# A change to a kernel

A Trainium2 kernel in raw Bass. Each change is traced through the code before it is run; then its result is given, and at the end why.

## The inputs

From the reference program:

~~~python
D_MODEL = 1024
BATCH = 1
SEQ = 256
DEPTH = 2
CHUNK = 64
Q_BLOCK = 128
HEAD_DIM = 64
A_HEADS = 8
A_KV_HEADS = 2
A_WINDOW = 128
A_WINDOW_CHUNKS = A_WINDOW // CHUNK
B_HEADS = 8
FORGET_BIAS_INIT = 2.0
C_HEADS = D_MODEL // (2 * HEAD_DIM)
A_Q = A_HEADS * HEAD_DIM
A_KV = A_KV_HEADS * HEAD_DIM
B_W = B_HEADS * HEAD_DIM
EVEN_IN = A_Q + 2 * A_KV + 3 * B_W + B_HEADS
EVEN_MIX = A_Q + B_W
C_QK = 2 * C_HEADS * HEAD_DIM
C_V = C_HEADS * 2 * HEAD_DIM
ODD_IN = 2 * C_QK + C_V
D_FF = 2816
N_EXPERTS = 8
TOP_K = 2
D_FF_EXPERT = 3584
MOE_BLOCK = 256
N_EVEN = (DEPTH + 1) // 2
N_ODD = DEPTH // 2
ALPHA = (2.0 * DEPTH) ** 0.25
BETA = (8.0 * DEPTH) ** -0.25
LN_EPS = 1e-5
RMS_EPS = 1e-5
NEG_INF = -1e30
kernel_name = "hybrid_swa_fox_diffattn_moe_deepnorm"
_drawn_inputs = setup_inputs
def setup_inputs(seed: int = 0) -> dict:
    key = jax.random.key(seed)
    ks = iter(jax.random.split(key, 32))
    def nrm(shape, scale):
        return scale * jax.random.normal(next(ks), shape, jnp.float32)
    D = D_MODEL
    return {
        "x": nrm((BATCH, SEQ, D), 1.0),
        "e_w_in": nrm((N_EVEN, D, EVEN_IN), D ** -0.5),
        "e_b_forget": FORGET_BIAS_INIT + nrm((N_EVEN, B_HEADS), 0.1),
        "e_sinks": nrm((N_EVEN, A_HEADS), 0.5),
        "e_w_out": nrm((N_EVEN, EVEN_MIX, D), BETA * EVEN_MIX ** -0.5),
        "e_ln1_g": 1.0 + nrm((N_EVEN, D), 0.02),
        "e_ln1_b": nrm((N_EVEN, D), 0.02),
        "e_w_gate": nrm((N_EVEN, D, D_FF), D ** -0.5),
        "e_w_up": nrm((N_EVEN, D, D_FF), D ** -0.5),
        "e_w_down": nrm((N_EVEN, D_FF, D), BETA * D_FF ** -0.5),
        "e_ln2_g": 1.0 + nrm((N_EVEN, D), 0.02),
        "e_ln2_b": nrm((N_EVEN, D), 0.02),
        "o_w_in": nrm((N_ODD, D, ODD_IN), D ** -0.5),
        "o_lambda_q1": nrm((N_ODD, HEAD_DIM), 0.1),
        "o_lambda_k1": nrm((N_ODD, HEAD_DIM), 0.1),
        "o_lambda_q2": nrm((N_ODD, HEAD_DIM), 0.1),
        "o_lambda_k2": nrm((N_ODD, HEAD_DIM), 0.1),
        "o_subln_g": 1.0 + nrm((N_ODD, 2 * HEAD_DIM), 0.02),
        "o_w_out": nrm((N_ODD, C_V, D), BETA * C_V ** -0.5),
        "o_ln1_g": 1.0 + nrm((N_ODD, D), 0.02),
        "o_ln1_b": nrm((N_ODD, D), 0.02),
        "o_w_router": nrm((N_ODD, D, N_EXPERTS), D ** -0.5),
        "o_w_gate": nrm((N_ODD, N_EXPERTS, D, D_FF_EXPERT), D ** -0.5),
        "o_w_up": nrm((N_ODD, N_EXPERTS, D, D_FF_EXPERT), D ** -0.5),
        "o_w_down": nrm((N_ODD, N_EXPERTS, D_FF_EXPERT, D), BETA * D_FF_EXPERT ** -0.5),
        "o_ln2_g": 1.0 + nrm((N_ODD, D), 0.02),
        "o_ln2_b": nrm((N_ODD, D), 0.02),
    }
def setup_inputs(seed=0):
    import zlib
    import numpy as np
    out = dict(_drawn_inputs(seed))
    spreads = {}
    factors = {'e_b_forget': 64.0,
     'e_sinks': 8.0,
     'o_lambda_q1': 3.264,
     'o_lambda_k1': 5.007,
     'o_lambda_q2': 3.233,
     'o_lambda_k2': 4.407,
     'o_subln_g': 7.521,
     'o_ln2_g': 7.793,
     'o_ln2_b': 7.844}
    for name, (base, spread) in spreads.items():
        noise = np.random.default_rng([zlib.crc32(name.encode()), seed]).standard_normal(out[name].shape)
        drawn = base * np.exp(spread * noise) if base else spread * noise
        out[name] = __import__('jax').numpy.asarray(drawn.astype(out[name].dtype))
    for name, factor in factors.items():
        out[name] = (out[name] * factor).astype(out[name].dtype)
    return out
~~~

## The kernel

This version passes the check below. Parts that the changes do not touch are left out, as marked.

~~~python
from contextlib import ExitStack
import numpy as np
import concourse.bass as bass
from concourse import mybir
ALU = mybir.AluOpType
ACT = mybir.ActivationFunctionType
AX_X = mybir.AxisListType.X
F32 = mybir.dt.float32
F32R = mybir.dt.float32r
I32 = mybir.dt.int32
P = 128
D = 1024
TOK = 256
TB = TOK // P
KT = D // P
CHUNK = 64
DH = 64
HEADS = 8
A_Q, A_KV, B_W = 512, 128, 512
# ... lines 20 to 25 left out
BIG = 3.0e38
UNIT = 2048
FC = D_FF // 256
EC = D_FFE // 512
U_IN_E, U_OUT, U_FFN, U_IN_O = 10, 4, 3 * FC, 12
K_OUT_E = U_IN_E
K_FFN = K_OUT_E + U_OUT
K_IN_O = K_FFN + U_FFN
K_OUT_O = K_IN_O + U_IN_O
# ... lines 35 to 51 left out
        EXP_ORDER += [("down", _c - 1, 0), ("down", _c - 1, 1)]
EXP_ORDER += [("down", EC - 1, 0), ("down", EC - 1, 1)]
C_ID, C_TRI, C_QS, C_IOTA, C_REV, C_END = 0, 128, 384, 388, 516, 524
# ... lines 55 to 61 stand in the diff
def slope(h):
    return 2.0 ** (-(h + 1))
# ... lines 64 to 70 left out
def trunk(nc, x_in, w_dense, w_moe, cst, bias_cst, vec_rows, sinks, b_forget, lam_rows, subln, w_router, out):
    with ExitStack() as ctx:
        def sb(name, shape, dt=F32):
            return ctx.enter_context(nc.sbuf_tensor(name, shape, dt))
        def sem(name):
            return ctx.enter_context(nc.semaphore(name))
# ... lines 77 to 80 left out
        acc = sb("acc", [P, TB, D])
# ... lines 82 to 85 left out
        htmp = sb("htmp", [P, 512])
        work = sb("work", [P, 1536])
        con = sb("con", [P, C_END])
        wrh = sb("wrh", [P, KT, N_EXP], F32R)
        wrl = sb("wrl", [P, KT, N_EXP], F32R)
        mx = sb("mx", [P, 2, 8])
        negm = sb("negm", [P, 2, 8])
        sm = sb("sm", [P, 2, 8])
        den = sb("den", [P, 2, 8])
# ... lines 95 to 100 stand in the diff
        std = sb("std", [P, 2, 8])
        eps = sb("eps", [P, 1])
        lam = sb("lam", [P, 4])
# ... lines 104 to 118 stand in the diff
        vo = extra[:, 4096:6144].rearrange("p (t n) -> p t n", t=TB)
        S = [extra[:, 6144 + 2048 * i:8192 + 2048 * i].rearrange("p (h n) -> p h n", h=8) for i in range(2)]
        PT = [extra[:, 10240 + 2048 * i:12288 + 2048 * i].rearrange("p (k n) -> p k n", k=2) for i in range(2)]
        gb_extra = extra[:, 12288:14336].rearrange("p (i n) -> p i n", i=2)
        gb_last = raw[:, 0:2048].rearrange("p (i n) -> p i n", i=2)
        bias = work[:, 0:B_END]
# ... lines 125 to 131 stand in the diff
        rt = [htmp[:, 16 * i:16 * i + 16].rearrange("p (t n) -> p t n", t=TB) for i in range(16)]
        r1 = [htmp[:, 256 + 2 * i:258 + 2 * i] for i in range(8)]
        ident = con[:, C_ID:C_ID + 128]
        tri = con[:, C_TRI:C_TRI + 128]
        ones = con[:, C_TRI + 128:C_TRI + 256]
        iota = con[:, C_IOTA:C_IOTA + 128]
        revidx = con[:, C_REV:C_REV + 8]
        ps = [ctx.enter_context(nc.psum_tensor(f"ps{i}", [P, 512], F32)) for i in range(8)]
        loaded = [sem(f"loaded{i}") for i in range(SLOTS)]
        c_in = sem("consts_in")
        x_in_s = sem("x_in")
        small_in = sem("small_in")
        gb_in = sem("gain_bias_in")
        hi_rdy = sem("hi_ready")
        lo_rdy = sem("lo_ready")
        w_used = sem("w_used")
        src_rdy = sem("src_ready")
# ... lines 149 to 151 left out
        in_ev = sem("proj_evacuated")
        s_ps = sem("scores_in_psum")
        s_max = sem("scores_biased")
        neg_rdy = sem("negmax_ready")
        e_rdy = sem("exp_ready")
        snk_exp = sem("sink_exp_ready")
        tr_ps = sem("probs_t_in_psum")
        pt_ev = sem("probs_t_ready")
        o_ps = sem("attn_out_in_psum")
        o_ev = sem("attn_out_ready")
# ... lines 162 to 168 stand in the diff
        std_rdy = sem("std_ready")
        f_ps = sem("ffn_in_psum")
# ... lines 171 to 196 left out
        sc_ps = sem("scattered_in_psum")
        sc_acc = sem("scattered_added")
# ... lines 199 to 204 stand in the diff
        def unit(t, j):
            return t[:, j % SPLIT_AHEAD, :]
# ... lines 207 to 216 left out
        def _(sp):
# ... lines 218 to 249 left out
            for tb in range(TB):
                sp.wait_ge(src_rdy, 9 + tb)
                sp.dma_start(out[0, tb * P:(tb + 1) * P, :], x[:, tb, :]).then_inc(stored, 16)
# ... lines 253 to 264 stand in the diff
                pool.wait_ge(s, v)
                pool.dma_start(gb_extra, vec_rows[n].partition_broadcast(P)).then_inc(gb_in, 16)
# ... lines 267 to 272 left out
            pool.dma_start(gb_last, vec_rows[3].partition_broadcast(P)).then_inc(gb_in, 16)
        @block.tensor
        def _(pe):
            mm = pe.matmul
# ... lines 277 to 280 left out
            def turn(t, banks=(0, 1, 2, 3)):
                src = acc if t in (1, 4) else x
                for tb in range(TB):
# ... lines 284 to 290 left out
                    for half in range(2):
                        for i in range(4):
                            kt = 4 * half + i
# ... lines 294 to 298 left out
            def to_rows(k, bank):
                h, l = as_cols(whi, k), as_cols(wlo, k)
                for b in range(2):
                    for kt in range(KT):
                        c = slice(b * P, b * P + P)
                        r = three(ps[bank][:, b * TOK:(b + 1) * TOK], h[:, kt, c], l[:, kt, c],
                                  xth[:, kt, :], xtl[:, kt, :], kt == 0, kt == KT - 1)
                return r
            def to_cols(k, bank, n):
                h, l = as_cols(whi, k), as_cols(wlo, k)
                for tb in range(TB):
                    for kt in range(KT):
                        t = slice(tb * P, tb * P + P)
# ... lines 312 to 404 stand in the diff
                    for tb in range(TB):
                        for n in range(2):
                            c = slice(n * 512, n * 512 + 512)
                            r = three(yb(tb, n)[:, :], lh(r2, tb), ll(r2, tb), h[:, r2, c], l[:, r2, c],
                                      i == 0 and r2 == 0, i == n_rows - 1 and r2 == 1)
                r.then_inc(w_used, 1)
            def out_proj(k0):
                for i in range(U_OUT):
                    pe.wait_ge(lo_rdy, k0 + i + 1)
                    mix_rows(k0 + i, i, U_OUT,
# ... lines 415 to 421 stand in the diff
            turn(2)
            for i, (what, c) in enumerate(FFN_ORDER):
                k = K_FFN + i
                pe.wait_ge(lo_rdy, k + 1)
                if what == "down":
                    pe.wait_ge(f_lo, c + 1)
                    mix_rows(k, c, FC,
                             lambda r2, tb: hth[:, r2 * TOK + tb * P:r2 * TOK + (tb + 1) * P],
                             lambda r2, tb: htl[:, r2 * TOK + tb * P:r2 * TOK + (tb + 1) * P])
                else:
                    if what == "gate" and c >= 2:
                        pe.wait_ge(f_h, c - 1)
# ... lines 434 to 440 stand in the diff
            turn(5)
            pe.wait_ge(wr_l, 1)
            for kt in range(KT):
# ... lines 444 to 458 left out
            def gather(n):
                pe.wait_ge(oh_rdy, n + 1)
                for kt in range(KT):
                    bank = ps[1 if kt < 4 else 3]
# ... lines 463 to 535 left out
        def _(act):
            A = act.activation
            def hi(wait, used, j, slot):
                act.wait_ge(loaded[slot], wait)
                if used is not None:
                    act.wait_ge(w_used, used)
                A(unit(whi, j), raw[:, slot * UNIT:(slot + 1) * UNIT], ACT.Copy).then_inc(hi_rdy, 1)
# ... lines 543 to 545 left out
            def turned(t, banks=(0, 1, 2, 3)):
                for i in range(4):
                    tb, half = divmod(i, 2)
# ... lines 549 to 557 stand in the diff
                for h in range(8):
                    A(S[g % 2][:, h, 0:nk], S[g % 2][:, h, 0:nk], ACT.Exp, bias=negm[:, g % 2, h:h + 1],
# ... lines 560 to 618 stand in the diff
            split(1)
            split(2)
            act.wait_ge(small_in, 7 * 16)
            A(wrh[:, :, :], wr_raw, ACT.Copy).then_inc(wr_h, 1)
            act.wait_ge(lam_v, 1)
            A(lam[:, 0:2], lam[:, 0:2], ACT.Exp).then_inc(lam_s, 1)
            for k in range(N_DENSE):
# ... lines 626 to 641 stand in the diff
                    if what == "up":
                        act.wait_ge(w_used, k + 1)
                        if c:
                            act.wait_ge(f_lo, c)
                        A(htmp[:, :], ps[c % 2][:, :], ACT.Silu).then_inc(f_silu, 1)
                        if c == 0:
                            act.wait_ge(f_h, 1)
                            A(hth[:, :], htmp[:, :], ACT.Copy).then_inc(f_hi, 1)
                    if what == "down" and c < FC - 1:
                        act.wait_ge(w_used, k + 1)
# ... lines 652 to 667 stand in the diff
            act.wait_ge(flag_rdy, 1)
            A(y, iota.unsqueeze(1).to_broadcast([P, 8, P]), ACT.Copy, scale=0.0).then_inc(ye_rdy, 1)
            A(ohot_t, con[:, 0:256], ACT.Copy, scale=0.0).then_inc(oht_rdy, 1)
# ... lines 671 to 675 left out
            def expert(e):
                for j, (what, c, half) in enumerate(EXP_ORDER):
# ... lines 678 to 692 left out
                    if j == PER_EXP - 1:
                        act.wait_ge(w_used, e * PER_EXP + (N_DENSE + j + 1))
# ... lines 695 to 702 left out
            with act.If(more > 0):
                with act.Fori(N_EXP, 2 * N_EXP) as e:
# ... lines 705 to 712 stand in the diff
            def link(r):
                chained[0] += 1
                r.then_inc(dve_self, 1)
                dve.wait_ge(dve_self, chained[0])
            def lo(count, j, slot):
                dve.wait_ge(hi_rdy, count)
                dve.tensor_tensor(unit(wlo, j), raw[:, slot * UNIT:(slot + 1) * UNIT],
                                  unit(whi, j).bitcast(F32), ALU.subtract).then_inc(lo_rdy, 1)
            def split(k):
                lo(k + 1, k, dense_slot(k)[0])
            def turned(t, banks=(0, 1, 2, 3)):
                for i in range(4):
                    tb, half = divmod(i, 2)
                    part = (slice(None), slice(4 * half, 4 * half + 4), slice(tb * P, (tb + 1) * P))
                    dve.wait_ge(xth_rdy, 4 * t + i + 1)
                    dve.tensor_tensor(xtl[part], ps[banks[i]][:, :].rearrange("p (k n) -> p k n", k=4),
                                      xth[part].bitcast(F32), ALU.subtract).then_inc(xtl_rdy, 1)
# ... lines 730 to 736 stand in the diff
                    dve.wait_ge(s_ps, 4 * g + i // 2 + 1)
# ... lines 738 to 745 stand in the diff
                                                  in1=snk[:, 1, :], op0=ALU.mult, op1=ALU.min))
                    dve.tensor_tensor(den[:, g % 2, :], snk[:, 0, :], negm[:, g % 2, :], ALU.add).then_inc(neg_rdy, 1)
                else:
                    dve.tensor_scalar(negm[:, g % 2, :], mx[:, g % 2, :], -1.0, None, ALU.mult).then_inc(neg_rdy, 1)
            def head_out(g):
                kind, qblk, mp = GROUPS[g]
                r8 = rec[:, g % 2, :]
                dve.wait_ge(e_rdy, 8 * g + 8)
                if kind == "A":
                    dve.wait_ge(snk_exp, g + 1)
                    link(dve.tensor_tensor(sm[:, g % 2, :], sm[:, g % 2, :], den[:, g % 2, :], ALU.add))
                link(dve.reciprocal(r8, sm[:, g % 2, :]))
                if kind == "C" and mp == 1:
                    link(dve.tensor_scalar(r8, r8, lam[:, 3:4], None, ALU.mult))
                dve.wait_ge(o_ps, g + 1)
# ... lines 761 to 773 stand in the diff
                        if half == 0:
                            link(r)
                    else:
                        t = htmp[:, :].rearrange("p (h n) -> p h n", h=4)
                        link(dve.tensor_tensor(t, p4, rb, ALU.mult))
                        r = dve.tensor_tensor(o, o, t, ALU.add)
                        if half == 0:
                            link(r)
                r.then_inc(o_ev, 1)
                dve.wait_ge(o_ev, g + 1)
            def head_norm(qblk):
                for half in range(2):
                    o = acc[:, qblk, half * 512:(half + 1) * 512]
                    link(dve.tensor_tensor(htmp[:, :], o, o, ALU.mult))
                    r = dve.reduce_sum(var[:, qblk, 4 * half:4 * half + 4],
                                       htmp[:, :].rearrange("p (h n) -> p h n", h=4), axis=AX_X)
                    if half == 0:
                        link(r)
                r.then_inc(var_rdy, 1)
            def head_norm_end(qblk):
                dve.wait_ge(std_rdy, 5 + qblk)
                link(dve.reciprocal(std[:, qblk, :], std[:, qblk, :]))
# ... lines 796 to 811 stand in the diff
                for tb in range(TB):
                    for h in range(2):
                        c = slice(h * 512, h * 512 + 512)
                        if units is not None:
# ... lines 816 to 831 stand in the diff
            turned(0)
            split(1)
            split(2)
            dve.wait_ge(small_in, 7 * 16)
            dve.wait_ge(wr_h, 1)
            dve.tensor_tensor(wrl[:, :, :], wr_raw, wrh[:, :, :].bitcast(F32), ALU.subtract).then_inc(wr_l, 1)
# ... lines 838 to 844 stand in the diff
            link(dve.tensor_scalar(lam[:, 3:4], lam[:, 2:3], -LAMBDA_INIT, None, ALU.add))
# ... lines 846 to 853 stand in the diff
                    dve.scalar_tensor_tensor(out=fz[:, 2, :], in0=fz[:, 1, :], scalar=-1.0, in1=fz[:, 1, :],
                                             op0=ALU.mult, op1=ALU.max).then_inc(fg_v, 1)
                    dve.wait_ge(fg_s, 1)
                    dve.tensor_scalar(fz[:, 3, :], fz[:, 2, :], 1.0, None, ALU.add).then_inc(fg_v, 1)
                    dve.wait_ge(fg_v, 2)
# ... lines 859 to 863 left out
                    link(dve.tensor_tensor(fz[:, 7, :], fz[:, 4, :], fz[:, 5, :], ALU.add))
                    dve.tensor_scalar(fz[:, 8, :], fz[:, 1, :], 0.0, None, ALU.min).then_inc(fg_v, 1)
# ... lines 866 to 871 stand in the diff
                    norm(0, 0, gb_extra, K_FFN)
                    turned(2)
                if K_FFN <= k < K_IN_O:
                    what, c = FFN_ORDER[k - K_FFN]
                    if what == "up":
                        dve.wait_ge(f_silu, c + 1)
                        dve.tensor_tensor(htmp[:, :], htmp[:, :], ps[2 + c % 2][:, :], ALU.mult).then_inc(f_h, 1)
# ... lines 879 to 1002 left out
def col_units(w):
    n = w.shape[1] // 256
    return w.reshape(KT, P, n, 256).transpose(2, 1, 0, 3).reshape(n, P, UNIT)
def row_units(w):
    n = w.shape[0] // 256
    return w.reshape(n, 2, P, D).transpose(0, 2, 1, 3).reshape(n, P, UNIT)
def dense_stream(e_w_in, e_w_out, e_w_gate, e_w_up, e_w_down, o_w_in, o_w_out):
    w = e_w_in
# ... lines 1011 to 1024 stand in the diff
        for j, (what, c, half) in enumerate(EXP_ORDER):
            if what == "down":
                r = c * 512 + half * 256
# ... lines 1028 to 1034 left out
def kernel(**inputs):
# ... lines 1036 to 1038 left out
    cst, bias_cst = constants()
# ... lines 1040 to 1062 left out
~~~

## The check

Each version is built for the chip and then run in the instruction-level simulator with its race detector on. The run must end, and the outputs must be finite and agree with the reference within bounds. A version can fail by a data race, a semaphore race, a deadlock, NaN or inf, wrong values, a read of memory that it has not written, or a refusal by the build. The simulator fills memory that was never written with NaN and refuses most reads of bytes that still belong to an earlier tile. The race detector takes semaphore waits and drains, with what follows from them, as order. Queue order serves between TensorE's matmuls and transposes, except in the row-tile case below; on another engine it does not order a compute instruction's write after an earlier compute instruction's read, whatever the distance. It also counts as data races, when nothing orders them, two engines on one PSUM bank and 32-partition quadrant, reads included; two matmuls from different row tiles of one tiling mode into one bank and quadrant; and two Pool instructions in which different Q7 cores both read or both write the same 16 partitions, the cores being counted from each operand's start partition. A wait on an engine's compute instruction covers its earlier compute instructions. Most reads of SBUF or PSUM bytes last written under another tensor's name are refused, padding included.

## Change 1, to the kernel above

~~~diff
--- before.py
+++ after.py
@@ -55,7 +55,7 @@
 BIAS_W = 384
 B_A, B_B, B_C, B_END = 0, 384, 768, 1152
 GROUPS = [("A", 0, 0), ("A", 1, 0), ("B", 0, 0), ("B", 1, 0),
-          ("C", 0, 0), ("C", 0, 1), ("C", 1, 0), ("C", 1, 1)]
+          ("C", 0, 0), ("C", 1, 0), ("C", 0, 1), ("C", 1, 1)]
 TR_BEFORE = [0]
 for _g in GROUPS:
     TR_BEFORE.append(TR_BEFORE[-1] + 2 * (_g[1] + 1))
@@ -95,6 +95,8 @@
         rec = sb("rec", [P, 2, 8])
         snk = sb("snk", [P, 3, 8])
         logf = sb("logf", [P, TB, 8])
+        cumtok = sb("cumtok", [P, TB, 8])
+        biasb = sb("biasb", [P, 8, BIAS_W])
         stats = sb("stats", [P, TB, 2, 6])
         mv = sb("mv", [P, TB, 2])
         var = sb("var", [P, 2, 8])
@@ -104,15 +106,13 @@
         posm = sb("posm", [P, TB, 17])
         gates = sb("gates", [P, TB, 17])
         flag = sb("flag", [1, 1], I32)
-        lgt = sb("lgt", [8, TOK])
+        lgt = biasb[0:8, 0, 0:TOK]
         extra = raw[:, DENSE_SLOTS * UNIT:]
         qa = extra[:, 0:1024].rearrange("p (b t) -> p b t", t=TOK)
         ka = extra[:, 1024:1536].rearrange("p (b t) -> p b t", t=TOK)
         qb = extra[:, 1536:2560].rearrange("p (b t) -> p b t", t=TOK)
         kb = extra[:, 2560:3584].rearrange("p (b t) -> p b t", t=TOK)
         ve = extra[:, 3584:4864].rearrange("p (t n) -> p t n", t=TB)
-        cumt = extra[:, 4864:5120]
-        ncumt = extra[:, 5120:5376]
         fz = extra[:, 5376:5520].rearrange("p (i n) -> p i n", n=16)
         qo = extra[:, 0:2048].rearrange("p (b t) -> p b t", t=TOK)
         ko = extra[:, 2048:4096].rearrange("p (b t) -> p b t", t=TOK)
@@ -125,7 +125,7 @@
         wr_raw = work[:, B_END:B_END + 64].rearrange("p (k n) -> p k n", n=8)
         sub_g = work[:, B_END + 64:B_END + 192]
         lam_in = work[:, B_END + 192:B_END + 384].rearrange("p (i n) -> p i n", n=DH)
-        lam_in2 = sb("lam_in2", [P, DH])
+        lam_in2 = biasb[:, 0, 0:DH]
         y = work[:, 0:1024]
         ohot = work[:, 1024:1280].rearrange("p (t s) -> p t s", t=TB)
         ohot_t = work[:, 1280:1536]
@@ -162,7 +162,7 @@
         fg_v = sem("forget_vector")
         fg_s = sem("forget_scalar")
         cum_ps = sem("cum_in_psum")
-        cum_rdy = sem("cum_ready")
+        bb_rdy = sem("b_bias_ready")
         lam_v = sem("lambda_sums")
         lam_s = sem("lambda_exps")
         var_rdy = sem("var_ready")
@@ -199,6 +199,9 @@
         dve_self = sem("vector_chain")
         act_self = sem("scalar_chain")
         stored = sem("stored")
+        OUT_BANKS = [(0,), (1,), (6,), (7,), (0, 1), (2, 3), (6, 7), (6, 7)]
+        def prob_banks(g):
+            return (6, 7) if g % 4 < 2 else (4, 5)
         SCORE_ORDER = (0, 2, 1, 3, 4, 6, 5, 7)
         def score_at(h):
             return ps[2 * (h % 2) + h // 4], (h // 2 % 2) * 256
@@ -253,12 +256,11 @@
             sp.wait_ge(stored, 32)
         @block.gpsimd
         def _(pool):
-            pool.dma_start(con[:, :], cst).then_inc(c_in, 16)
             pool.dma_start(bias, bias_cst).then_inc(small_in, 16)
             pool.dma_start(snk[:, 0, :], sinks.partition_broadcast(P)).then_inc(small_in, 16)
             pool.dma_start(snk[:, 2, :], b_forget.partition_broadcast(P)).then_inc(small_in, 16)
             pool.dma_start(lam_in, lam_rows[0:3].partition_broadcast(P)).then_inc(small_in, 16)
-            pool.dma_start(lam_in2[:, :], lam_rows[3].partition_broadcast(P)).then_inc(small_in, 16)
+            pool.dma_start(lam_in2, lam_rows[3].partition_broadcast(P)).then_inc(small_in, 16)
             pool.dma_start(sub_g, subln.partition_broadcast(P)).then_inc(small_in, 16)
             pool.dma_start(wr_raw, w_router).then_inc(small_in, 16)
             for n, (s, v) in enumerate(((o_ev, 4), (src_rdy, 2), (o_ev, 8))):
@@ -312,93 +314,108 @@
                         r = three(ps[bank][:, tb * 256:tb * 256 + n], xth[:, kt, t], xtl[:, kt, t],
                                   h[:, kt, 0:n], l[:, kt, 0:n], kt == 0, kt == KT - 1)
                 return r
-            def project(k0, n_t, widths):
-                for i in range(n_t + len(widths)):
+            def project(k0, kinds):
+                g = 0 if k0 == 0 else 4
+                seen = 0 if k0 == 0 else U_IN_E
+                for i, width in enumerate(kinds):
                     k = k0 + i
-                    seen = (k - k0) + (0 if k0 == 0 else U_IN_E)
-                    if i >= 4:
-                        pe.wait_ge(in_ev, seen - 3)
+                    if i >= 2:
+                        pe.wait_ge(in_ev, seen + i - 1)
                     pe.wait_ge(lo_rdy, k + 1)
-                    if i < n_t:
-                        r = to_rows(k, 4 + i % 4)
+                    r = to_cols(k, 4 + i % 2, width) if width else to_rows(k, 4 + i % 2)
+                    r.then_inc(w_used, 1)
+                    if k == 1:
+                        cumulate()
+                    if i == 4:
+                        pe.wait_ge(in_ev, seen + 4)
+                        scores(g)
+                    if i == 5:
+                        turn_probs(g)
+                    if i == 6:
+                        scores(g + 1)
+                    if i == 7:
+                        turn_probs(g + 1)
+                    if i == 8:
+                        pe.wait_ge(in_ev, seen + 8)
+                        values(g)
+                    if i == 9:
+                        values(g + 1)
+            def scores(g):
+                kind, qblk, mp = GROUPS[g]
+                nk = P * (qblk + 1)
+                q_cols = slice(qblk * P, qblk * P + P)
+                if g == 0:
+                    pe.wait_ge(bb_rdy, 1)
+                if g % 2:
+                    pe.wait_ge(s_max, 8 * g)
+                elif g % 4:
+                    pe.wait_ge(o_ev, g)
+                for h in SCORE_ORDER:
+                    rows = slice(64 * (h % 2), 64 * (h % 2) + 64)
+                    if kind == "A":
+                        q, kk = qa[rows, h // 2, q_cols], ka[rows, int(h // 4 != h % 2), 0:nk]
+                    elif kind == "B":
+                        q, kk = qb[rows, h // 2, q_cols], kb[rows, h // 2, 0:nk]
                     else:
-                        r = to_cols(k, 4 + i % 4, widths[i - n_t])
-                    r.then_inc(w_used, 1)
+                        b = 4 * mp + h // 2
+                        q, kk = qo[rows, b, q_cols], ko[rows, b, 0:nk]
+                    bank, c0 = score_at(h)
+                    r = mm(bank[:, c0:c0 + nk], q, kk, start=True, stop=True)
+                    if h & 2:
+                        r.then_inc(s_ps, 1)
+            def cumulate():
+                pe.wait_ge(fg_v, 4)
+                mm(ps[6][:, 0:8], tri, logf[:, 0, :], start=True, stop=True)
+                mm(ps[6][:, 8:16], ones, logf[:, 0, :], start=True, stop=False)
+                mm(ps[6][:, 8:16], tri, logf[:, 1, :], start=False, stop=True).then_inc(cum_ps, 1)
+                for h in range(8):
+                    o = ps[h // 2][:, (h % 2) * 256:(h % 2) * 256 + 256]
+                    f = [logf[:, b, h:h + 1].to_broadcast([P, P]) for b in range(TB)]
+                    mm(o[:, 0:P], f[0], tri, start=True, stop=True)
+                    mm(o[:, P:TOK], f[0], ones, start=True, stop=False)
+                    r = mm(o[:, P:TOK], f[1], tri, start=False, stop=True)
+                    if h % 2:
+                        r.then_inc(cum_ps, 1)
+            def turn_probs(g):
+                n = TR_BEFORE[g]
+                for kt in range(GROUPS[g][1] + 1):
+                    for half in range(2):
+                        if n >= 2:
+                            pe.wait_ge(pt_ev, n - 1)
+                        pe.wait_ge(e_rdy, 8 * g + 4 * half + 4)
+                        for i in range(4):
+                            r = pe.transpose(ps[prob_banks(g)[half]][:, i * P:(i + 1) * P],
+                                             S[g % 2][:, 4 * half + i, kt * P:(kt + 1) * P], ident)
+                        r.then_inc(tr_ps, 1)
+                        n += 1
+            def values(g):
+                kind, qblk, _ = GROUPS[g]
+                pe.wait_ge(pt_ev, TR_BEFORE[g + 1])
+                if g == 7:
+                    pe.wait_ge(o_ev, g)
+                for h in range(8):
+                    if kind == "C":
+                        o = ps[OUT_BANKS[g][h // 4]][:, (h % 4) * P:(h % 4) * P + P]
+                    else:
+                        o = ps[OUT_BANKS[g][0]][:, h * DH:(h + 1) * DH]
+                    for kt in range(qblk + 1):
+                        if kind == "A":
+                            v = ve[:, kt, (h // 4) * DH:(h // 4) * DH + DH]
+                        elif kind == "B":
+                            v = ve[:, kt, A_KV + h * DH:A_KV + (h + 1) * DH]
+                        else:
+                            v = vo[:, kt, h * P:(h + 1) * P]
+                        r = mm(o, PT[g % 2][:, kt, h * P:(h + 1) * P], v, start=kt == 0, stop=kt == qblk)
+                r.then_inc(o_ps, 1)
             def attention(layer):
-                gs = range(4 * layer, 4 * layer + 4)
                 pe.wait_ge(in_ev, U_IN_E if layer == 0 else U_IN_E + U_IN_O)
-                def scores(g):
-                    kind, qblk, mp = GROUPS[g]
-                    nk = P * (qblk + 1)
-                    q_cols = slice(qblk * P, qblk * P + P)
-                    if g % 4:
-                        pe.wait_ge(s_max, 8 * g)
-                    if kind == "B" and qblk == 0:
-                        cumulate()
-                    for h in SCORE_ORDER:
-                        rows = slice(64 * (h % 2), 64 * (h % 2) + 64)
-                        if kind == "A":
-                            q, kk = qa[rows, h // 2, q_cols], ka[rows, int(h // 4 != h % 2), 0:nk]
-                        elif kind == "B":
-                            q, kk = qb[rows, h // 2, q_cols], kb[rows, h // 2, 0:nk]
-                        else:
-                            b = 4 * mp + h // 2
-                            q, kk = qo[rows, b, q_cols], ko[rows, b, 0:nk]
-                        bank, c0 = score_at(h)
-                        o = bank[:, c0:c0 + nk]
-                        r = mm(o, q, kk, start=True, stop=kind != "B")
-                        if kind == "B":
-                            r0 = 64 * (h % 2)
-                            pick = ident[r0:r0 + 8, r0 + h:r0 + h + 1]
-                            mm(o, pick.to_broadcast([8, P]), ncumt[r0:r0 + 8, 0:nk], start=False, stop=False)
-                            r = mm(o, cumt[r0:r0 + 8, q_cols], pick.to_broadcast([8, nk]), start=False, stop=True)
-                        if h & 2:
-                            r.then_inc(s_ps, 1)
-                def cumulate():
-                    pe.wait_ge(fg_v, 4)
-                    for r0 in (0, 64):
-                        mm(ps[7][r0:r0 + 8, 0:P], logf[:, 0, :], tri, start=True, stop=True)
-                        mm(ps[7][r0:r0 + 8, P:TOK], logf[:, 0, :], ones, start=True, stop=False)
-                        r = mm(ps[7][r0:r0 + 8, P:TOK], logf[:, 1, :], tri, start=False, stop=True)
-                    r.then_inc(cum_ps, 1)
-                    pe.wait_ge(cum_rdy, 1)
-                def turn_probs(g):
-                    n = TR_BEFORE[g]
-                    for kt in range(GROUPS[g][1] + 1):
-                        for half in range(2):
-                            if n >= 2:
-                                pe.wait_ge(pt_ev, n - 1)
-                            pe.wait_ge(e_rdy, 8 * g + 4 * half + 4)
-                            for i in range(4):
-                                r = pe.transpose(ps[4 + half][:, i * P:(i + 1) * P],
-                                                 S[g % 2][:, 4 * half + i, kt * P:(kt + 1) * P], ident)
-                            r.then_inc(tr_ps, 1)
-                            n += 1
-                def values(g):
-                    kind, qblk, _ = GROUPS[g]
-                    pe.wait_ge(pt_ev, TR_BEFORE[g + 1])
-                    if g >= 2:
-                        pe.wait_ge(o_ev, g if kind == "C" else g - 1)
-                    for h in range(8):
-                        if kind == "C":
-                            o = ps[6 + h // 4][:, (h % 4) * P:(h % 4) * P + P]
-                        else:
-                            o = ps[6 + g % 2][:, h * DH:(h + 1) * DH]
-                        for kt in range(qblk + 1):
-                            if kind == "A":
-                                v = ve[:, kt, B_W + (h // 4) * DH:B_W + (h // 4) * DH + DH]
-                            elif kind == "B":
-                                v = ve[:, kt, h * DH:(h + 1) * DH]
-                            else:
-                                v = vo[:, kt, h * P:(h + 1) * P]
-                            r = mm(o, PT[g % 2][:, kt, h * P:(h + 1) * P], v, start=kt == 0, stop=kt == qblk)
-                    r.then_inc(o_ps, 1)
-                scores(gs[0])
-                for g in gs:
-                    if g + 1 in gs:
-                        scores(g + 1)
-                    turn_probs(g)
-                    values(g)
+                g = 4 * layer + 2
+                scores(g)
+                scores(g + 1)
+                turn_probs(g)
+                values(g)
+                turn_probs(g + 1)
+                values(g + 1)
             def mix_rows(k, i, n_rows, lh, ll):
                 h, l = as_rows(whi, k), as_rows(wlo, k)
                 for r2 in range(2):
@@ -415,7 +432,7 @@
                              lambda r2, tb: xth[:, 2 * i + r2, tb * P:(tb + 1) * P],
                              lambda r2, tb: xtl[:, 2 * i + r2, tb * P:(tb + 1) * P])
             turn(0)
-            project(0, 7, [256, 256, 136])
+            project(0, [136] + 7 * [None] + [256, 256])
             attention(0)
             turn(1)
             out_proj(K_OUT_E)
@@ -434,7 +451,7 @@
                     r = to_rows(k, (0 if what == "gate" else 2) + c % 2)
                     r.then_inc(w_used, 1)
             turn(3)
-            project(K_IN_O, 8, [256] * 4)
+            project(K_IN_O, 4 * [None] + 4 * [256] + 4 * [None])
             attention(1)
             turn(4)
             out_proj(K_OUT_O)
@@ -549,9 +566,12 @@
                     act.wait_ge(xt_ps, 4 * t + i + 1)
                     A(xth[:, 4 * half:4 * half + 4, tb * P:(tb + 1) * P],
                       ps[banks[i]][:, :].rearrange("p (k n) -> p k n", k=4), ACT.Copy).then_inc(xth_rdy, 1)
-            def root(n, i, w, scale=1.0):
+            def root(n, i, v, scale=1.0):
                 act.wait_ge(var_rdy, n + 1)
-                A(std[:, i, 0:w], var[:, i, 0:w], ACT.Sqrt, bias=eps[:, 0:1], scale=scale).then_inc(std_rdy, 1)
+                A(std[:, i, 0:v.shape[1]], v, ACT.Sqrt, bias=eps[:, 0:1], scale=scale).then_inc(std_rdy, 1)
+            def norm_roots(n):
+                for tb in range(TB):
+                    root(n + tb, tb, mv[:, tb, 1:2])
             def exps(g):
                 act.wait_ge(neg_rdy, g + 1)
                 nk = P * (GROUPS[g][1] + 1)
@@ -560,59 +580,66 @@
                       accum_out=sm[:, g % 2, h:h + 1]).then_inc(e_rdy, 1)
                 if GROUPS[g][0] == "A":
                     A(den[:, g % 2, :], den[:, g % 2, :], ACT.Exp).then_inc(snk_exp, 1)
+            def probs_out(g):
+                n = TR_BEFORE[g]
+                if g >= 2:
+                    act.wait_ge(o_ps, g - 1)
+                for kt in range(GROUPS[g][1] + 1):
+                    for half in range(2):
+                        act.wait_ge(tr_ps, n + 1)
+                        A(PT[g % 2][:, kt, half * 512:(half + 1) * 512], ps[prob_banks(g)[half]][:, :],
+                          ACT.Copy).then_inc(pt_ev, 1)
+                        n += 1
+            def between(layer, i):
+                g = 4 * layer
+                if i in (4, 6):
+                    exps(g + (i - 4) // 2)
+                if i in (5, 7):
+                    probs_out(g + (i - 5) // 2)
             def attention(layer):
-                gs = range(4 * layer, 4 * layer + 4)
-                exps(gs[0])
-                for g in gs:
-                    n = TR_BEFORE[g]
-                    if g >= 2:
-                        act.wait_ge(o_ps, g - 1)
-                    for kt in range(GROUPS[g][1] + 1):
-                        for half in range(2):
-                            act.wait_ge(tr_ps, n + 1)
-                            A(PT[g % 2][:, kt, half * 512:(half + 1) * 512], ps[4 + half][:, :],
-                              ACT.Copy).then_inc(pt_ev, 1)
-                            n += 1
-                    if g == 0:
-                        act.wait_ge(cum_ps, 1)
-                        for r0 in (0, 64):
-                            A(cumt[r0:r0 + 8, :], ps[7][r0:r0 + 8, 0:TOK], ACT.Copy)
-                            r = A(ncumt[r0:r0 + 8, :], ps[7][r0:r0 + 8, 0:TOK], ACT.Copy, scale=-1.0)
-                        r.then_inc(cum_rdy, 1)
-                    if g + 1 in gs:
-                        exps(g + 1)
-                    if g in (5, 7):
-                        root(4 + (g - 5) // 2, (g - 5) // 2, 8, 1.0 / P)
+                g = 4 * layer + 2
+                exps(g)
+                probs_out(g)
+                exps(g + 1)
+                if layer == 1:
+                    root(4, 0, var[:, 0, :], 1.0 / P)
+                probs_out(g + 1)
+                if layer == 1:
+                    root(5, 1, var[:, 1, :], 1.0 / P)
             def evac_even(i):
-                b = ps[4 + i % 4][:, :].rearrange("p (b t) -> p b t", b=2)
+                b = ps[4 + i % 2][:, :].rearrange("p (b t) -> p b t", b=2)
                 act.wait_ge(w_used, i + 1)
-                if i < 2:
+                if i == 0:
+                    A(ve[:, :, 0:A_KV], b[:, :, 0:A_KV], ACT.Copy)
+                    r = A(fz[:, 0, :].rearrange("p (t n) -> p t n", t=TB), b[:, :, A_KV:A_KV + 8], ACT.Copy)
+                elif i < 3:
                     for s in range(2):
-                        r = A(qa[:, 2 * i + s, :], b[:, s, :], ACT.Copy, scale=con[:, C_QS + 2 * i + s:C_QS + 2 * i + s + 1])
-                elif i == 2:
+                        blk = 2 * (i - 1) + s
+                        r = A(qa[:, blk, :], b[:, s, :], ACT.Copy, scale=con[:, C_QS + blk:C_QS + blk + 1])
+                elif i == 3:
                     r = A(ka[:, :, :], b, ACT.Copy)
-                elif i < 5:
-                    r = A(qb[:, 2 * (i - 3):2 * (i - 3) + 2, :], b, ACT.Copy, scale=DH ** -0.5)
-                elif i < 7:
-                    r = A(kb[:, 2 * (i - 5):2 * (i - 5) + 2, :], b, ACT.Copy)
-                elif i < 9:
-                    r = A(ve[:, :, (i - 7) * 256:(i - 6) * 256], b, ACT.Copy)
+                elif i < 6:
+                    r = A(qb[:, 2 * (i - 4):2 * (i - 4) + 2, :], b, ACT.Copy, scale=DH ** -0.5)
+                elif i < 8:
+                    r = A(kb[:, 2 * (i - 6):2 * (i - 6) + 2, :], b, ACT.Copy)
                 else:
-                    A(ve[:, :, B_W:B_W + A_KV], b[:, :, 0:A_KV], ACT.Copy)
-                    r = A(fz[:, 0, :].rearrange("p (t n) -> p t n", t=TB), b[:, :, A_KV:A_KV + 8], ACT.Copy)
+                    r = A(ve[:, :, A_KV + (i - 8) * 256:A_KV + (i - 7) * 256], b, ACT.Copy)
                 r.then_inc(in_ev, 1)
             def evac_odd(i):
-                b = ps[4 + i % 4][:, :].rearrange("p (b t) -> p b t", b=2)
+                b = ps[4 + i % 2][:, :].rearrange("p (b t) -> p b t", b=2)
                 act.wait_ge(w_used, K_IN_O + i + 1)
-                if i < 4:
-                    for s in range(2):
-                        blk = 2 * i + s
-                        r = A(qo[:, blk, :], b[:, s, :], ACT.Copy, scale=con[:, C_QS + blk % 4:C_QS + blk % 4 + 1])
-                elif i < 8:
-                    r = A(ko[:, 2 * (i - 4):2 * (i - 4) + 2, :], b, ACT.Copy)
+                if 4 <= i < 8:
+                    r = A(vo[:, :, (i - 4) * 256:(i - 3) * 256], b, ACT.Copy)
                 else:
-                    r = A(vo[:, :, (i - 8) * 256:(i - 7) * 256], b, ACT.Copy)
+                    blk = 4 * (i // 8) + 2 * (i % 2)
+                    if i % 4 < 2:
+                        for s in range(2):
+                            r = A(qo[:, blk + s, :], b[:, s, :], ACT.Copy,
+                                  scale=con[:, C_QS + (blk + s) % 4:C_QS + (blk + s) % 4 + 1])
+                    else:
+                        r = A(ko[:, blk:blk + 2, :], b, ACT.Copy)
                 r.then_inc(in_ev, 1)
+            act.dma_start(con[:, :], cst).then_inc(c_in, 16)
             act.wait_ge(c_in, 16)
             split(0)
             turned(0)
@@ -626,16 +653,17 @@
                 split(k + SPLIT_AHEAD)
                 if k < U_IN_E:
                     evac_even(k)
-                if k == U_IN_E - 1:
+                    between(0, k)
+                if k == 0:
                     act.wait_ge(fg_v, 1)
                     A(fz[:, 2, :], fz[:, 2, :], ACT.Exp, scale=-1.0).then_inc(fg_s, 1)
                     act.wait_ge(fg_v, 2)
                     A(fz[:, 4, :], fz[:, 3, :], ACT.Ln).then_inc(fg_s, 1)
+                if k == U_IN_E - 1:
                     attention(0)
                     turned(1)
                 if k == K_FFN - 1:
-                    root(0, 0, 1)
-                    root(1, 1, 1)
+                    norm_roots(0)
                     turned(2)
                 if K_FFN <= k < K_IN_O:
                     what, c = FFN_ORDER[k - K_FFN]
@@ -652,16 +680,15 @@
                         act.wait_ge(f_h, c + 2)
                         A(hth[:, :], htmp[:, :], ACT.Copy).then_inc(f_hi, 1)
                 if k == K_IN_O - 1:
-                    root(2, 0, 1)
-                    root(3, 1, 1)
+                    norm_roots(2)
                     turned(3)
                 if K_IN_O <= k < K_OUT_O:
                     evac_odd(k - K_IN_O)
+                    between(1, k - K_IN_O)
                 if k == K_OUT_O - 1:
                     attention(1)
                     turned(4)
-            root(6, 0, 1)
-            root(7, 1, 1)
+            norm_roots(6)
             turned(5)
             act.wait_ge(top_v, 1)
             A(r1[3], r1[2], ACT.Exp).then_inc(top_s, 1)
@@ -705,8 +732,7 @@
                     expert(e)
             with act.Else():
                 act.nop()
-            root(8, 0, 1)
-            root(9, 1, 1)
+            norm_roots(8)
         @block.vector
         def _(dve):
             chained = [0]
@@ -730,7 +756,7 @@
             def score_max(g):
                 kind, qblk, _ = GROUPS[g]
                 nk = P * (qblk + 1)
-                b0 = {"A": B_A, "B": B_B, "C": B_C}[kind] + P * qblk
+                b0 = P * qblk
                 if g % 4 >= 2:
                     dve.wait_ge(tr_ps, TR_BEFORE[g - 1])
                 for i, h in enumerate(SCORE_ORDER):
@@ -738,8 +764,11 @@
                     bank, c0 = score_at(h)
                     dve.tensor_tensor_reduce(
                         out=S[g % 2][:, h, 0:nk], in0=bank[:, c0:c0 + nk],
-                        in1=bias[:, b0:b0 + nk], scale=1.0 if kind == "B" else slope(h), scalar=-BIG,
-                        op0=ALU.add, op1=ALU.max, accum_out=mx[:, g % 2, h:h + 1]).then_inc(s_max, 1)
+                        in1=biasb[:, h, b0:b0 + nk] if kind == "B" else
+                        bias[:, (B_A if kind == "A" else B_C) + b0:(B_A if kind == "A" else B_C) + b0 + nk],
+                        scale=1.0 if kind == "B" else slope(h), scalar=-BIG,
+                        op0=ALU.subtract if kind == "B" else ALU.add, op1=ALU.max,
+                        accum_out=mx[:, g % 2, h:h + 1]).then_inc(s_max, 1)
                 dve.wait_ge(s_max, 8 * g + 8)
                 if kind == "A":
                     link(dve.scalar_tensor_tensor(out=negm[:, g % 2, :], in0=mx[:, g % 2, :], scalar=-1.0,
@@ -761,13 +790,13 @@
                 if kind != "C":
                     o = acc[:, qblk, (0 if kind == "A" else 512):(512 if kind == "A" else 1024)]
                     r = dve.tensor_tensor(o.rearrange("p (h n) -> p h n", h=8),
-                                          ps[6 + g % 2][:, :].rearrange("p (h n) -> p h n", h=8),
+                                          ps[OUT_BANKS[g][0]][:, :].rearrange("p (h n) -> p h n", h=8),
                                           r8.unsqueeze(2).to_broadcast([P, 8, DH]), ALU.mult)
                     r.then_inc(o_ev, 1)
                     return
                 for half in range(2):
                     o = acc[:, qblk, half * 512:(half + 1) * 512].rearrange("p (h n) -> p h n", h=4)
-                    p4 = ps[6 + half][:, :].rearrange("p (h n) -> p h n", h=4)
+                    p4 = ps[OUT_BANKS[g][half]][:, :].rearrange("p (h n) -> p h n", h=4)
                     rb = r8[:, 4 * half:4 * half + 4].unsqueeze(2).to_broadcast([P, 4, P])
                     if mp == 0:
                         r = dve.tensor_tensor(o, p4, rb, ALU.mult)
@@ -796,16 +825,24 @@
                 o = acc[:, qblk, :].rearrange("p (h n) -> p h n", h=8)
                 link(dve.tensor_tensor(o, o, std[:, qblk, :].unsqueeze(2).to_broadcast([P, 8, P]), ALU.mult))
                 dve.tensor_tensor(o, o, sub_g.unsqueeze(1).to_broadcast([P, 8, P]), ALU.mult).then_inc(src_rdy, 1)
+            def between(layer, i):
+                g = 4 * layer
+                if i in (4, 6):
+                    score_max(g + (i - 4) // 2)
+                if i in (8, 9):
+                    head_out(g + i - 8)
             def attention(layer):
-                gs = range(4 * layer, 4 * layer + 4)
-                score_max(gs[0])
-                for g in gs:
-                    if g + 1 in gs:
-                        score_max(g + 1)
-                    head_out(g)
-                    if g in (5, 7):
-                        head_norm((g - 5) // 2)
-                        head_norm_end((g - 5) // 2)
+                g = 4 * layer + 2
+                score_max(g)
+                score_max(g + 1)
+                head_out(g)
+                if layer == 1:
+                    head_norm(0)
+                    head_norm_end(0)
+                head_out(g + 1)
+                if layer == 1:
+                    head_norm(1)
+                    head_norm_end(1)
             def norm(n, roots, gb, units=None):
                 if units is not None:
                     dve.wait_ge(w_used, units)
@@ -816,16 +853,16 @@
                             link(dve.scalar_tensor_tensor(out=acc[:, tb, c], in0=x[:, tb, c], scalar=ALPHA,
                                                           in1=yb(tb, h)[:, :], op0=ALU.mult, op1=ALU.add))
                         link(dve.bn_stats(stats[:, tb, h, :], acc[:, tb, c]))
-                    link(dve.bn_aggr(mv[:, tb, :], stats[:, tb, :, :]))
-                    dve.tensor_copy(var[:, tb, 0:1], mv[:, tb, 1:2]).then_inc(var_rdy, 1)
-                dve.wait_ge(gb_in, 16 * (n + 1))
-                for tb in range(TB):
+                    dve.bn_aggr(mv[:, tb, :], stats[:, tb, :, :]).then_inc(var_rdy, 1)
+                    dve.wait_ge(var_rdy, roots + tb + 1)
+                    if tb == 0:
+                        dve.wait_ge(gb_in, 16 * (n + 1))
+                    link(dve.scalar_tensor_tensor(out=x[:, tb, :], in0=acc[:, tb, :], scalar=mv[:, tb, 0:1],
+                                                  in1=gb[:, 0, :], op0=ALU.subtract, op1=ALU.mult))
                     dve.wait_ge(std_rdy, roots + tb + 1)
                     link(dve.reciprocal(std[:, tb, 0:1], std[:, tb, 0:1]))
-                    link(dve.tensor_scalar(x[:, tb, :], acc[:, tb, :], mv[:, tb, 0:1], std[:, tb, 0:1],
-                                           ALU.subtract, ALU.mult))
-                    link(dve.tensor_tensor(x[:, tb, :], x[:, tb, :], gb[:, 0, :], ALU.mult))
-                    dve.tensor_tensor(x[:, tb, :], x[:, tb, :], gb[:, 1, :], ALU.add).then_inc(src_rdy, 1)
+                    dve.scalar_tensor_tensor(out=x[:, tb, :], in0=x[:, tb, :], scalar=std[:, tb, 0:1],
+                                             in1=gb[:, 1, :], op0=ALU.mult, op1=ALU.add).then_inc(src_rdy, 1)
             link(dve.memset(eps[:, :], EPS))
             dve.wait_ge(c_in, 16)
             split(0)
@@ -838,7 +875,7 @@
             link(dve.tensor_scalar(snk[:, 1, :], snk[:, 0, :], -1.0, None, ALU.mult))
             link(dve.tensor_tensor_reduce(out=htmp[:, 0:DH], in0=lam_in[:, 0, :], in1=lam_in[:, 1, :], scale=1.0,
                                           scalar=0.0, op0=ALU.mult, op1=ALU.add, accum_out=lam[:, 0:1]))
-            dve.tensor_tensor_reduce(out=htmp[:, DH:2 * DH], in0=lam_in[:, 2, :], in1=lam_in2[:, :], scale=1.0,
+            dve.tensor_tensor_reduce(out=htmp[:, DH:2 * DH], in0=lam_in[:, 2, :], in1=lam_in2, scale=1.0,
                                      scalar=0.0, op0=ALU.mult, op1=ALU.add, accum_out=lam[:, 1:2]).then_inc(lam_v, 1)
             dve.wait_ge(lam_s, 1)
             link(dve.tensor_tensor(lam[:, 2:3], lam[:, 1:2], lam[:, 0:1], ALU.subtract))
@@ -846,8 +883,8 @@
             link(dve.tensor_scalar(sub_g, sub_g, 1.0 - LAMBDA_INIT, None, ALU.mult))
             for k in range(N_DENSE):
                 split(k + SPLIT_AHEAD)
-                if k == U_IN_E - 1:
-                    dve.wait_ge(in_ev, U_IN_E)
+                if k == 0:
+                    dve.wait_ge(in_ev, 1)
                     for tb in range(TB):
                         link(dve.tensor_tensor(fz[:, 1, 8 * tb:8 * tb + 8], fz[:, 0, 8 * tb:8 * tb + 8],
                                                snk[:, 2, :], ALU.add))
@@ -866,6 +903,24 @@
                     dve.wait_ge(fg_v, 3)
                     dve.tensor_tensor(logf[:, :, :], fz[:, 8, :].rearrange("p (t n) -> p t n", t=TB),
                                       fz[:, 7, :].rearrange("p (t n) -> p t n", t=TB), ALU.subtract).then_inc(fg_v, 1)
+                if k == 2:
+                    dve.wait_ge(cum_ps, 1)
+                    link(dve.tensor_copy(cumtok[:, :, :], ps[6][:, 0:16].rearrange("p (t n) -> p t n", t=TB)))
+                    for h in range(8):
+                        dve.wait_ge(cum_ps, 2 + h // 2)
+                        for b in range(TB):
+                            c = slice(P * b, P * b + P * (b + 1))
+                            r = dve.scalar_tensor_tensor(
+                                out=biasb[:, h, c], in0=ps[h // 2][:, (h % 2) * 256:(h % 2) * 256 + P * (b + 1)],
+                                scalar=cumtok[:, b, h:h + 1], in1=bias[:, B_B + P * b:B_B + P * b + P * (b + 1)],
+                                op0=ALU.subtract, op1=ALU.subtract)
+                    r.then_inc(bb_rdy, 1)
+                    dve.wait_ge(bb_rdy, 1)
+                if k < U_IN_E:
+                    between(0, k)
+                if K_IN_O <= k < K_OUT_O:
+                    between(1, k - K_IN_O)
+                if k == U_IN_E - 1:
                     attention(0)
                     turned(1)
                 if k == K_FFN - 1:
@@ -1011,14 +1066,14 @@
     k0 = A_Q
     b0 = A_Q + 2 * A_KV
     ka = w[:, k0:k0 + A_KV]
-    cols = [w[:, 0:A_Q], ka, ka[:, DH:], ka[:, :DH],
-            w[:, b0:b0 + 3 * B_W], w[:, k0 + A_KV:b0], w[:, b0 + 3 * B_W:],
-            np.zeros((D, 120), w.dtype)]
+    cols = [w[:, k0 + A_KV:b0], w[:, b0 + 3 * B_W:], np.zeros((D, 120), w.dtype),
+            w[:, 0:A_Q], ka, ka[:, DH:], ka[:, :DH],
+            w[:, b0:b0 + 3 * B_W]]
     gate, up, down = col_units(e_w_gate), col_units(e_w_up), row_units(e_w_down)
     part = {"gate": gate, "up": up, "down": down}
     ffn = np.stack([part[what][c] for what, c in FFN_ORDER])
     return np.concatenate([col_units(np.concatenate(cols, axis=1)), row_units(e_w_out), ffn,
-                           col_units(o_w_in), row_units(o_w_out)])
+                           col_units(o_w_in)[[0, 1, 4, 5, 8, 9, 10, 11, 2, 3, 6, 7]], row_units(o_w_out)])
 def expert_stream(w_gate, w_up, w_down):
     out = np.empty((N_MOE + SPLIT_AHEAD, P, UNIT), w_gate.dtype)
     for e in range(N_EXP):
~~~

### Trace

1. Hunks, in order.
   - `GROUPS` layer 1 becomes C00, C10, C01, C11, so `TR_BEFORE` = 0,2,6,8,12,14,18,20,24.
   - New tensors `cumtok` and `biasb` [P,8,384]. `lgt` and `lam_in2` become views of `biasb`. `cumt` and `ncumt` go.
   - `cum_rdy` is replaced by `bb_rdy`. `OUT_BANKS` and `prob_banks` are added.
   - The `con` DMA moves to the ACT queue.
   - PE: `project` uses banks 4/5 and interleaves two groups per layer. `cumulate` writes ps0-3 and ps6. `attention` keeps the last two groups.
   - ACT: `root` takes its source, `norm_roots` and `between` are added, and the evacuations are renumbered.
   - DVE: B bias from `biasb`, `between`, per-block `norm`, and the bias build at k == 2.
   - Host: weight columns are permuted.

2. Host order against evacuation. Even cols are now v_A 128 + forget 8 + zeros 120 = unit 0, q_A units 1-2, ka and its swap unit 3, and B q/k/v units 4-9. `evac_even` takes 0 to `ve[:, :, 0:A_KV]` and `fz`, 1-2 to `qa` blocks 0-3, 3 to `ka`, 4-5 `qb`, 6-7 `kb`, 8-9 to `ve` from 128. `values` reads `A_KV + h * DH` for B. The odd permutation [0,1,4,5,8..11,2,3,6,7] gives q0-3, k0-3, v, q4-7, k4-7. With `blk = 4 * (i // 8) + 2 * (i % 2)`: i=0→0, 3→ko 2, 9→qo 6, 11→ko 6. Both agree, as do the `kinds` lists.

3. First reads of aliased bytes. `lam_in2` is DMA-written under `biasb`; DVE waits `small_in` 112, and seven DMAs still raise it. Could the k == 2 writes overtake the read of `lam_in2`? That read raises `lam_v`, ACT answers with `lam_s`, and `dve.wait_ge(lam_s, 1)` orders them. `lgt`'s accesses are in left-out lines; the bias readers finish long before the router. The `con` DMA is followed by `wait_ge(c_in, 16)` on ACT and DVE.

4. Forget chain at k=0. PE `to_cols(0, 4, 136)` raises w_used 1; ACT evacuates, in_ev 1; DVE builds `fz`, ACT does Exp and Ln, DVE raises fg_v 4. The middle lines of that chain are left out. PE raises w_used 2 for unit 1 before `pe.wait_ge(fg_v, 4)`, and lo_rdy 2 was raised before the DVE loop, so no cycle. Do the ps0-3 writes meet `turned(0)` reads? DVE finished those, having waited on ACT's, before fg_v 4.

5. `cumulate` arithmetic. The PSUM page says a first matmul clears has_written bits over the whole bank. Each two-matmul accumulation here (`f[0]`×ones, then `f[1]`×tri) is consecutive, with no start between. ps6 holds cum[token, h]; ps[h//2] holds cum[key] broadcast to every partition. `biasb` = cum_k − cum_q − mask, and `op0=ALU.subtract` gives s + cum_q − cum_k + mask, the old sum. Columns 0:128 and 128:384 are written for b=0,1; `b0 = P * qblk` reads exactly these. Each instruction has one PSUM tensor input, which is legal.

6. Is a bank read while PE fills it? cum_ps becomes 1 after ps6 and 2..5 after each odd h; DVE waits `2 + h // 2`, by which time both halves of that bank are done. `cumtok` is linked before use. `bb_rdy` is raised by the last write, waited by DVE itself and by `scores(0)`, so scores cannot overwrite ps0-3 early.

7. Layer 0 interleave.
   - i=2: in_ev 1 frees bank 4. i=3: in_ev 2 frees bank 5.
   - i=4: w_used 5, then in_ev 4 (ACT k=3), `scores(0)`. DVE k=4 runs `score_max(0)`, ACT k=4 `exps(0)`.
   - i=5: `turn_probs(0)` into ps6/7; the ps6 read by DVE precedes bb_rdy. ACT k=5 copies, pt_ev 2.
   - i=6: `scores(1)` waits s_max 8. i=7: n=2..5 wait pt_ev 1..4.
   - i=8: `values(0)` writes ps0. Did `score_max(1)` finish reading it? `turn_probs(1)` already waited e_rdy 16, which follows neg_rdy 2 and s_max 16. Closed.
   - i=9: `values(1)` writes ps1 by the same chain. DVE k=8,9 run `head_out(0)` and `(1)`, o_ev 2.

8. Deadlock question: ACT k waits w_used k+1 for its split; PE raises it before the interleaved work of trip k. PE trip k needs lo_rdy k+1, raised in DVE trip k−3 (SPLIT_AHEAD appears to be 3), and in_ev from ACT trip k−2. DVE's trip-4 wait is on scores issued in PE trip 4. No backward edge appears.

9. Tail of layer 0. `scores(2)` waits o_ev 2, so ps0/ps1 have been read. `turn_probs(2)` uses ps4/5 after in_ev 10. `values(2)` writes ps6 after pt_ev 8, past the group-1 copies; `values(3)` writes ps7. S[0] reuse waits tr_ps 2, S[1] tr_ps 6; PT reuse waits o_ps. The `negm`, `sm` and `rec` slots are separated by e_rdy waits in `head_out` and by neg_rdy.

10. Layer 1. At i=4 in_ev 14 covers q and k of mp 0; `scores(4)` has no bank wait, but lo_rdy of trip 3 follows DVE `turned(3)`. `values(4)` at i=8 needs `vo`: in_ev 18 covers it, banks 0/1. `values(5)` uses 2/3. `scores(6)` waits o_ev 6, so all four banks are free. `values(6)` on 6/7 waits pt_ev 20; `values(7)` waits o_ev 7. The mp=1 head adds to `acc` written by groups 4/5, after `dve.wait_ge(o_ev, g + 1)`. ACT `root(4)` sits after `exps(7)` and needs var_rdy 5 from `head_norm(0)`, which needs only o_ps 7, reached through `probs_out(6)`. No cycle.

11. Row tiles. Even heads use ps0/1 and odd heads ps2/3, so two row tiles never share a bank within a score pass; full-height matmuls on these banks are separated by the waits above.

12. `norm`. var_rdy runs 1-2, 3-4, 5-6 (head norms), 7-8, 9-10, matching `roots` and std_rdy. `bn_aggr` raises var_rdy and DVE waits for it before reading `mv`. ACT reads `mv[:, tb, 1:2]`, std is linked after reciprocal, and (acc−mean)·g·rstd+b is the same function. Early src_rdy for block 0 lets `turn` fill ps0-1 while block 1's `yb` is still read; `yb`'s definition is left out, but gate and up use 0-3 during accumulation, so it must lie in 4-7.

13. gb DMA. PT[1] and `gb_extra` share bytes; o_ev 4 and 8 still follow the last `values` reads, and layer 1's PT[1] writes follow norm(1).

14. Space grows by 12288 + 64 − 1024 − 256 = 11072 bytes per partition; `SLOTS` is left out, so no total can be formed.

15. Weighing: no printed line shows a fault. The riskiest new access is `values(0)` writing ps0, a scores bank, during projection; `pe.wait_ge(e_rdy, 8 * g + 4 * half + 4)` in `turn_probs(1)` closes it. Residual doubt lies in unseen space and load waits. The forecast is a pass.

Verdict before the run: it passes the check (chance of passing: 83 in 100).

### Result

The version passed the check.

## Why change 1 passed

A near version failed with a data race:

~~~text
PsumBankConflict: PSUM bank conflict (core 0): PE WRITE(ps0) and the earlier DVE READ(ps0) both use PSUM bank 0, partitions 0-31, and nothing orders them: the earlier instruction is DVE instruction #36 and engine PE is only synchronized with DVE instructions through #30.
[cut]
~~~

From that version to this one:

~~~diff
--- before.py
+++ after.py
@@ -56,5 +56,5 @@
 B_A, B_B, B_C, B_END = 0, 384, 768, 1152
 GROUPS = [("A", 0, 0), ("A", 1, 0), ("B", 0, 0), ("B", 1, 0),
-          ("C", 0, 0), ("C", 0, 1), ("C", 1, 0), ("C", 1, 1)]
+          ("C", 0, 0), ("C", 1, 0), ("C", 0, 1), ("C", 1, 1)]
 TR_BEFORE = [0]
 for _g in GROUPS:
@@ -163,4 +163,5 @@
         fg_s = sem("forget_scalar")
         cum_ps = sem("cum_in_psum")
+        bb_rdy = sem("b_bias_ready")
         lam_v = sem("lambda_sums")
         lam_s = sem("lambda_exps")
@@ -344,4 +345,6 @@
                 nk = P * (qblk + 1)
                 q_cols = slice(qblk * P, qblk * P + P)
+                if g == 0:
+                    pe.wait_ge(bb_rdy, 1)
                 if g % 2:
                     pe.wait_ge(s_max, 8 * g)
@@ -912,5 +915,6 @@
                                 scalar=cumtok[:, b, h:h + 1], in1=bias[:, B_B + P * b:B_B + P * b + P * (b + 1)],
                                 op0=ALU.subtract, op1=ALU.subtract)
-                    link(r)
+                    r.then_inc(bb_rdy, 1)
+                    dve.wait_ge(bb_rdy, 1)
                 if k < U_IN_E:
                     between(0, k)
~~~

The easiest break is the reuse of ps0-3. `cumulate` fills them with broadcast sums, and at k == 2 DVE reads them into `biasb` through `in0=ps[h // 2]`. `scores(0)` then writes the same banks, starting with head 0 in ps0.

The other waits before `scores(0)` do not cover these reads. At i == 4 PE waits for `lo_rdy` 5, raised by DVE's split of unit 4 in trip 1, before the bias build. `in_ev` 4 comes from ACT, and its chain does not follow the build.

In this version the last bias instruction does `r.then_inc(bb_rdy, 1)` and PE runs `pe.wait_ge(bb_rdy, 1)` when `g == 0`. By the stated check, a wait on an engine's compute instruction covers its earlier compute instructions, so all sixteen reads are ordered.

The near version ended with `link(r)`, which raises only `dve_self`, waited by DVE alone. Its message says PE's write of ps0 met DVE instruction #36 while PE was synchronized only through #30. Instruction #36 is likely the last bias read of ps0.

The rule comes from the message and the PSUM page: two engines may not use one bank and quadrant unordered, reads included. `biasb` itself is safe because DVE also waits on `bb_rdy`.

The trace in hindsight. Step 6 decided it: it named `bb_rdy`, raised by the last bias write and waited by DVE and by `scores(0)`, as what keeps scores off ps0-3. The near version's message confirms that this wait is needed. Step 15 instead ranked `values(0)` on ps0 as the riskiest access; its closing line, the `e_rdy` wait in `turn_probs(1)`, does hold.



Steps resting on left-out lines include 3 (`lgt`), 4 (part of the forget chain), 8 (`SPLIT_AHEAD` and ACT's `split`), 12 (`yb`) and 14 (`SLOTS`). The pass settles, for the simulator, the doubts over space and these reuses. It settles nothing about a chip, which was not run.

To carry over. When PSUM banks that another engine reads for a new precomputation are later rewritten by PE, look for a semaphore raised after the last such read and waited by PE before the first rewrite; a chain waited only by the reading engine, or an increment from before the reads, does not order them.
